# A change to a kernel

A Trainium2 kernel in raw Bass. Each change is traced through the code before it is run; then its result is given, and at the end why.

## The inputs

From the reference program:

~~~python
D_MODEL = 1024
BATCH = 1
SEQ = 1024
DEPTH = 1
N_META = 16
GRID_W = 64
HEAD_DIM = 64
N_Q_HEADS = 8
N_KV_HEADS = 2
GQA_GROUP = N_Q_HEADS // N_KV_HEADS
ATTN_WIDTH = N_Q_HEADS * HEAD_DIM
KV_WIDTH = N_KV_HEADS * HEAD_DIM
FOURIER_GROUPS = 8
FOURIER_GROUP_DIM = 64
FOURIER_WIDTH = FOURIER_GROUPS * FOURIER_GROUP_DIM
MIX_WIDTH = FOURIER_WIDTH + ATTN_WIDTH
IN_WIDTH = 2 * FOURIER_WIDTH + ATTN_WIDTH + 2 * KV_WIDTH + ATTN_WIDTH
SPLIT_POINTS = (FOURIER_WIDTH, 2 * FOURIER_WIDTH, 2 * FOURIER_WIDTH + ATTN_WIDTH,
                2 * FOURIER_WIDTH + ATTN_WIDTH + KV_WIDTH,
                2 * FOURIER_WIDTH + ATTN_WIDTH + 2 * KV_WIDTH)
Q_BLOCK = 128
ROPE_THETA = 10000.0
AXIS_ROT_DIM = HEAD_DIM // 2
AXIS_N_FREQ = AXIS_ROT_DIM // 2
EPS = 1e-6
ATT_HEADS = 8
ATT_WIDTH = ATT_HEADS * HEAD_DIM
CONV_GROUPS = 8
CONV_WIDTH = D_MODEL - ATT_WIDTH
CONV_K = 3
FFN_CONV_K = 3
D_FF = 2816
RMS_EPS = 1e-6
_drawn_inputs = setup_inputs
def setup_inputs(seed=0):
    out = dict(first_inputs(seed))
    for name, value in second_inputs(seed + 1).items():
        if name != "x":
            out[name + "_2"] = value
    return out
def setup_inputs(seed=0):
    import zlib
    import numpy as np
    out = dict(_drawn_inputs(seed))
    spreads = {}
    factors = {'b_fmix': 4.271, 'q_norm_g': 8.0, 'k_norm_g': 8.0}
    for name, (base, spread) in spreads.items():
        noise = np.random.default_rng([zlib.crc32(name.encode()), seed]).standard_normal(out[name].shape)
        drawn = base * np.exp(spread * noise) if base else spread * noise
        out[name] = __import__('jax').numpy.asarray(drawn.astype(out[name].dtype))
    for name, factor in factors.items():
        out[name] = (out[name] * factor).astype(out[name].dtype)
    return out
~~~

## The kernel

This version passes the check below. Parts that the changes do not touch are left out, as marked.

~~~python
from contextlib import ExitStack
import concourse.bass as bass
import numpy as np
from concourse import mybir
F32 = mybir.dt.float32
F32R = mybir.dt.float32r
ALU = mybir.AluOpType
ACT = mybir.ActivationFunctionType
AX = mybir.AxisListType.X
P = 128
D = 1024
KT = D // P
# ... lines 13 to 21 left out
FW = 512
# ... lines 23 to 59 left out
UNIT = 2 * KT * 3
HALF_UNIT = UNIT // 2
COVER = 20
AHEAD = 3 * UNIT + COVER
LAST = 20
# ... lines 65 to 98 left out
def spread(total, parts):
    return [total * (i + 1) // parts - total * i // parts for i in range(parts)]
def stick_tile(i):
    h, t = divmod(i, TT)
# ... lines 103 to 113 left out
def apportion(total, weights):
    bounds = [round(total * sum(weights[:i]) / sum(weights)) for i in range(len(weights) + 1)]
# ... lines 116 to 119 left out
def mix_slices():
    out = [[0, 0, 0] for _ in range(STEPS + 2)]
    for s, size in enumerate(SEGMENTS):
        first = 2 * TT * s - 1 if s else 0
        end = 2 * TT * (s + 1) - 2 if s < 3 else STEPS + 2
        total = UNIT * size - COVER + (HALF_UNIT if s < 3 else -LAST)
        for i, m in zip(range(first, end), apportion(total, [beside_share(i) for i in range(first, end)])):
# ... lines 127 to 185 left out
HT = FT // 2
STEPS_DOWN = 7 * HT
D1, D5, D6, D2, D7, D3, D4 = range(7)
F_BLOCKS = (((0, 0),), ((1, 0), (1, 1)), ((0, 0),), ((0, 1),), ((1, 1),), ((0, 1),), ((1, 1),))
W_BLOCKS = (((0, 0),), ((0, 1),), ((1, 1),), ((1, 0),), ((1, 1), (0, 1)), ((1, 1),), ())
F_SUM_TURN = {D5: 0, D6: 1, D7: 2, D3: 3}
W_SUM_TURN = {D5: 0, D6: 1, D2: 2, D7: 3}
def landed(q, blocks):
    return 16 + 16 * sum(len(blocks[x // HT]) for x in range(q % 4, q + 1, 4))
def f_summed(q):
    return SUMS + HT * F_SUM_TURN[q // HT] + q % HT + 1
def w_summed(q, n):
    return WEIGHT_SUMS + HT * W_SUM_TURN[n] + q % HT + 1
# ... lines 199 to 204 left out
def w_low(q):
    if q < 4:
        return "up_lo", OPERANDS + q + 1
    if q < HT:
        return "up_lo", OPERANDS + 6 + 2 * (q - 4)
    return "dn_w_lo", q - HT + 1
# ... lines 211 to 227 left out
up_in0 up_in1 up_sum up_hi up_lo up_used up_copy up_whole up_bank t_sum t_hi t_lo
dn_mm dn_sq dn_w_lo up_c up_s up_g up_f f_out f_stored
""".split()
def two_block_kernel(nc, a, const, scratch, out):
    ctx = ExitStack()
    with ctx:
        S = {name: ctx.enter_context(nc.semaphore(name)) for name in SEMS}
        TM = tm_signals()
# ... lines 236 to 360 left out
        FSUMS = at("ffn_mid_sums", [P, HT, FW], R1 + 8192)
        GL = at("last_gain", [P, D], R1 + 13824)
        JUNK3 = at("junk3", [P, FW], R1 + 14848)
        WT2 = at("w_down_sums", [P, HT, FW], R1 + 16384)
# ... lines 365 to 367 left out
        WRL = at("w_down_raw", [P, 4, 2 * FW], R2 + 17408)
# ... lines 369 to 411 left out
        def f_source(eng, q):
            n, i = divmod(q, HT)
            if n in F_SUM_TURN:
                eng.wait_ge(S["t_sum"], f_summed(q))
                return down_raw(q)[:, 0:FW] if n == D7 else FSUMS[:, i, :]
            eng.wait_ge(S[f"rows_in{q % 4}"], landed(q, F_BLOCKS))
            return down_raw(q)[:, 0:FW]
        def w_source(eng, q):
            n, i = divmod(q, HT)
            if n in (D5, D6, D7, D4):
                eng.wait_ge(S["up_sum"], w_summed(q, D2 if n == D4 else n))
            else:
                eng.wait_ge(S[f"rows_in{4 + q % 4}"], landed(q, W_BLOCKS))
            return WRL[:, q % 4, 0:FW] if n in (D2, D7, D3) else WT2[:, i, :]
# ... lines 426 to 470 left out
                r = DH * (g % 2)
                sp.dma_start(WBD[r:r + DH, g // 2, r:r + DH], a["w_fmix"][0, g]).then_inc(S["cw_in"], 16)
        @block.sync
        def _(sp):
            sp.dma_start(IDENT[:, :], const["ident"]).then_inc(S["consts"], 16)
            sp.dma_start(GROW[:, :], a["norm_g"][0, :].rearrange("(k p) -> k p", p=P)).then_inc(S["consts"], 16)
            sp.dma_start(XALL[:, 1, :], x_tile(1)).then_inc(S["rows_in1"], 16)
            up = a["w_up_2"][0].rearrange("(k p) n -> p k n", p=P)
            for n, c in enumerate(ORDER):
                if c == 2:
                    small_loads(sp)
                if c == C_BR:
                    sp.wait_ge(S["vh_set"], HEADS)
                    sp.wait_ge(S["vh_hi"], HEADS)
                    for b in range(2):
                        sp.wait_ge(S[f"at_st{b}"], 16 * (PAIRS // 4 * 3 // 2))
                    for f in range(3):
                        sp.dma_start(ATR[:, f, :], scratch["att"][P * f:P * f + P, :]).then_inc(S["as_in"], 16)
                if c == C_BR + 1:
                    sp.wait_ge(S["z_mm"], STEPS)
                    sp.wait_ge(S["cv_st"], 64)
                    for f in range(4):
                        sp.dma_start(CTR[:, f, :], scratch["conv"][P * f:P * f + P, :]).then_inc(S["ct_in"], 16)
                if n >= 2:
                    sp.wait_ge(S["w_split"], n - 1)
                if c >= C_UP:
                    sp.dma_start(WS[:, n % 2, 0:WCH].rearrange("p (k n) -> p k n", k=KT),
                                 up[:, :, (c - C_UP) * FF:(c - C_UP) * FF + P]).then_inc(S[f"w_staged{n % 2}"], 16)
                    continue
                width, parts = w_dram[c]
                for first, src in parts if c else ():
                    size = int(np.prod(src.shape[1:]))
                    dst = WS[:, n % 2, first:first + size]
                    if len(src.shape) == 3:
                        dst = dst.rearrange("p (k n) -> p k n", k=src.shape[1])
                    sp.dma_start(dst, src).then_inc(S[f"w_staged{n % 2}"], 16)
                if c < 2:
                    for t in ((3,), (5, 7))[c]:
                        sp.dma_start(XALL[:, t, :], x_tile(t)).then_inc(S[f"rows_in{t}"], 16)
            for c in range(C_UP + 2, C_UP + 4):
                f, g = divmod(c - C_UP, 2)
                sp.wait_ge(S["w_split"], c - 1)
                sp.dma_start(WS[:, c % 2, 0:WCH].rearrange("p (k n) -> p k n", k=KT),
                             up[:, :, P * f + FF * g:P * f + FF * g + P]).then_inc(S[f"w_staged{c % 2}"], 16)
            def load_pair(m):
                if m == 0:
                    sp.wait_ge(S["w_split"], C_UP + 4)
                elif m == 1:
                    sp.wait_ge(S["w_used"], C_UP + 2)
                else:
                    sp.wait_ge(S["up_lo"], 7 * (m - 1))
                for g in range(2):
                    first = FF * g + P * (CLASSIC + m)
                    dst = RAW2[:, g, :] if m % 2 else WS[:, g, 0:WCH]
                    sp.dma_start(dst.rearrange("p (k n) -> p k n", k=KT), up[:, :, first:first + P])\
                        .then_inc(S[f"up_in{m % 2}"], 16)
            def store_mid(f):
                sp.wait_ge(S["up_f"], f + 2)
                sp.dma_start(scratch["ffn_mid"][P * f:P * f + P, :], FFS[:, f % 2, :]).then_inc(S[f"spill{f % 2}"], 16)
            down = a["w_down_2"][0]
            def load_f(q):
                n, i = divmod(q, HT)
                if q < 2:
                    sp.wait_ge(S["up_lo"], 7 * (FAST - 1))
                elif q < 4:
                    sp.wait_ge(S["up_used"], fast_done(FAST - 1, S3))
                else:
                    sem, value = f_low(q - 4)
                    sp.wait_ge(S[sem], value)
                for x, (h, g) in enumerate(F_BLOCKS[n]):
                    j = i + HT * g
                    sp.wait_ge(S[f"spill{j % 2}"], GATES_OUT + 16 * (j // 2 + 1))
                    sp.dma_start(down_raw(q)[:, FW * x:FW * x + FW], scratch["ffn_mid"][P * j:P * j + P, FW * h:FW * h + FW])\
                        .then_inc(S[f"rows_in{q % 4}"], 16)
            def load_w(q):
                n, i = divmod(q, HT)
                if q < HT:
                    sp.wait_ge(S["up_used"], fast_done(FAST - 1, S1 if q < 8 else S2))
                if q == HT:
                    sp.wait_ge(S["up_lo"], OPERANDS)
                if q >= 4:
                    sem, value = w_low(q - 4)
                    sp.wait_ge(S[sem], value)
                for x, (g, h) in enumerate(W_BLOCKS[n]):
                    j = i + HT * g
                    dst = WT2[:, i, :] if n == D1 else WRL[:, q % 4, FW * x:FW * x + FW]
                    sp.dma_start(dst, down[P * j:P * j + P, FW * h:FW * h + FW]).then_inc(S[f"rows_in{4 + q % 4}"], 16)
            load_pair(0)
            load_pair(1)
            store_mid(0)
            load_pair(2)
            store_mid(1)
            for m in range(3, FAST):
                load_pair(m)
                store_mid(m - 1)
            load_f(0)
            load_f(1)
            store_mid(FT - 3)
            for q in range(4):
                load_w(q)
            store_mid(FT - 2)
            load_f(2)
            load_f(3)
            for q in range(4, 8):
                load_f(q)
                load_w(q)
            store_mid(FT - 1)
            for q in range(8, STEPS_DOWN):
                load_f(q)
                load_w(q)
        @block.gpsimd
        def _(pool):
            def split(c, s, hi, lo, width, staged, free, used="w_used"):
                pool.wait_ge(S[f"w_staged{s}"], staged)
                if free is not None:
                    pool.wait_ge(S[used], free)
                w = width - 8
                pool.tensor_tensor(hi[:, w:width], WS[:, s, w:width], ZERO[:, :], ALU.add)
                pool.tensor_scalar(hi[:, 0:w], WS[:, s, 0:w], 1.0, 0.0, ALU.mult, ALU.add).then_inc(S["w_hi"], 1)
                pool.wait_ge(S["w_hi"], c + 1)
                pool.tensor_tensor(lo[:, 0:width], WS[:, s, 0:width], plain(hi[:, 0:width]),
                                   ALU.subtract).then_inc(S["w_split"], 1)
            pool.memset(ONE[:, 1:2], 1.0).then_inc(S["zero_set"], 1)
            pool.memset(ZERO[:, :], 0.0).then_inc(S["zero_set"], 1)
            pool.wait_ge(S["zero_set"], 2)
            peeled = C_KV + 4
            staged = [0, 0]
            for c in range(peeled):
                staged[c % 2] += 16 * len(w_dram[c][1])
                if c == C_FIN:
                    pool.wait_ge(S["v_chain"], REFINE * 3)
                elif c == C_DFT:
                    pool.wait_ge(S["fold_sum"], 2)
                elif c == C_DFT + 2:
                    pool.wait_ge(S["fold_sum"], 8)
                split(c, c % 2, *slot(c), w_dram[c][0], staged[c % 2], c - 3 if c >= 4 else None)
            pool.wait_ge(S["tm_free"], T_KV)
            pool.memset(plain(VV[:, TT, :, :]), 0.0).then_inc(S["vv_set"], 1)
            pool.memset(plain(VV[:, 0:TT, :, DH:2 * DH]), 1.0).then_inc(S["vv_set"], 1)
            pool.wait_ge(S["vv_set"], 2)
            pool.memset(plain(VV[0:META, TT, :, DH:2 * DH]), 1.0).then_inc(S["vv_set"], 1)
            pool.memset(plain(VV[META_LO:META_LO + META, TT, :, DH:2 * DH]), 1.0).then_inc(S["vv_set"], 1)
            pool.wait_ge(S["vv_set"], 4)
            def run(c_from, c_to, parts):
                whole = (c_to - c_from) // 4 * 4
                if whole:
                    with pool.Fori(0, whole // 4) as i:
                        for k in range(4):
                            c = c_from + k
                            split(i * 4 + c, c % 2, *slot(c), WCH,
                                  i * (32 * parts) + (staged[c % 2] + 16 * parts * (k // 2 + 1)), i * 4 + (c - 3))
                    for x in range(2):
                        staged[x] += 8 * parts * whole
                for c in range(c_from + whole, c_to):
                    staged[c % 2] += 16 * parts
                    split(c, c % 2, *slot(c), WCH, staged[c % 2], c - 3)
            run(peeled, C_OUT + 3, 1)
            pool.wait_ge(S["w_split"], C_OUT + 3)
            def gated(p):
                row, _, buf = pair_place(p)
                b = p // 2
                pool.wait_ge(S["o_bank"], p + 1)
                pool.wait_ge(S[f"gate_in{b % 2}"], 16 * (b // 2 + 1))
                pool.tensor_tensor(OT[row, buf, :], OT[row, buf, :], AG[row, b % 2, PAIR * (p % 2):PAIR * (p % 2) + PAIR],
                                   ALU.mult).then_inc(S["o_out"], 1)
            def gated_lo(p):
                row, col, buf = pair_place(p)
                pool.wait_ge(S["o_hi"], p + 1)
                pool.tensor_tensor(MIXA[row, 1, p // 8, col], OT[row, buf, :], plain(MIXA[row, 0, p // 8, col]),
                                   ALU.subtract).then_inc(S["o_lo"], 1)
            pool.wait_ge(S["pr_t"], KTILES + TT)
            pool.memset(plain(PTM[:, :]), 0.0).then_inc(S["pt_zero"], 1)
            pool.wait_ge(S["pt_zero"], 1)
            for i in range(STEPS):
                t = slice(P * (i % 4), P * (i % 4) + P)
                pool.wait_ge(S["pt_hi"], 3 * i + 3)
                if i >= 7:
                    pool.wait_ge(S["o_out"], (i - 7) // 2 + 1)
                if i >= 10:
                    pool.wait_ge(S["o_lo"], (i - 10) // 2 + 1)
                pool.tensor_scalar(PTM[META_VLO:META_VLO + META, t], plain(PTM[0:META, t]), 1.0, 0.0,
                                   ALU.mult, ALU.add).then_inc(S["pt_meta"], 1)
                pool.wait_ge(S["pt_meta"], i + 1)
                if i == 1:
                    run(C_OUT + 3, C_OUT + 4, 1)
                    pool.wait_ge(S["w_split"], C_OUT + 4)
                if i >= 6 and i % 2 == 0:
                    gated((i - 6) // 2)
                if i >= 9 and i % 2:
                    gated_lo((i - 9) // 2)
            gated(PAIRS - 3)
            gated_lo(PAIRS - 4)
            gated(PAIRS - 2)
            gated_lo(PAIRS - 3)
            gated(PAIRS - 1)
            gated_lo(PAIRS - 2)
            gated_lo(PAIRS - 1)
            run(C_OUT + 4, C_BR, 1)
            run(C_BR, C_OUT2, 2)
            for n in range(C_OUT2, C_UP + 4):
                c = ORDER[n] if n < len(ORDER) else n
                staged[n % 2] += 16
                if c == C_UP + 2:
                    pool.wait_ge(S["nt_xn"], N_A4 + TT)
                if c in (C_UP, C_UP + 1):
                    split(n, n % 2, SIDE[:, c - C_UP, 0, :], SIDE[:, c - C_UP, 1, :], WCH, staged[n % 2], C_OUT2)
                else:
                    split(n, n % 2, *slot(c), WCH, staged[n % 2], c - 3)
            def weight_sums(m):
                if m:
                    pool.wait_ge(S["up_lo"], 7 * m)
                else:
                    pool.wait_ge(S["w_used"], C_UP + 2)
                pool.wait_ge(S[f"up_in{m % 2}"], 32 * (m // 2 + 1))
                a11, a12, a21, a22 = (raw_operand(m, o) for o in (A11, A12, S1, A22))
                s2, s3, s4 = (raw_operand(m, o) for o in (S2, S3, S4))
                pool.tensor_tensor(s3, a11, a21, ALU.subtract).then_inc(S["up_sum"], 1)
                pool.wait_ge(S["up_sum"], 4 * m + 1)
                pool.tensor_tensor(a21, a21, a22, ALU.add).then_inc(S["up_sum"], 1)
                pool.wait_ge(S["up_sum"], 4 * m + 2)
                pool.tensor_tensor(s2, a21, a11, ALU.subtract).then_inc(S["up_sum"], 1)
                pool.wait_ge(S["up_sum"], 4 * m + 3)
                pool.tensor_tensor(s4, a12, s2, ALU.subtract).then_inc(S["up_sum"], 1)
            def operand_lo(m, o):
                hi, lo = fast_slot(o)
                pool.wait_ge(S["up_hi"], fast_done(m, o))
                pool.tensor_tensor(lo, raw_operand(m, o), plain(hi), ALU.subtract).then_inc(S["up_lo"], 1)
            for m in range(FAST):
                weight_sums(m)
                for o in range(7):
                    operand_lo(m, o)
            def down_f_lo(q):
                pool.wait_ge(S["t_hi"], SUMS + q + 1)
                pool.tensor_tensor(FS[:, q % 4, 1, :], f_source(pool, q), plain(FS[:, q % 4, 0, :]),
                                   ALU.subtract).then_inc(S["up_lo"], 1)
            def down_w_lo(q):
                hi, lo = fast_slot(q % 8)
                pool.wait_ge(S["up_hi"], OPERANDS + q + 1)
# ... lines 709 to 717 stand in the diff
            def settle(nt=0, tm=0, fm=0):
                for name, count in (("nt_free", 2 * nt), ("tm_free", tm), ("fm_free", fm)):
                    if count:
                        pe.wait_ge(S[name], count)
            def three(dst, sh, sl, mh, ml, first, last, skip_group_check=False):
                pe.matmul(dst, sh, mh, start=first, stop=False, skip_group_check=skip_group_check)
                pe.matmul(dst, sh, ml, start=False, stop=False, skip_group_check=skip_group_check)
                return pe.matmul(dst, sl, mh, start=False, stop=last, skip_group_check=skip_group_check)
            def transpose_tile(n, n0, first_use, rows=P):
                pe.wait_ge(S["nt_xn"], n + 1)
                if n - first_use >= 2:
                    pe.wait_ge(S["nt_free"], 2 * (n - 1))
                for h in range(2):
                    for k in range(4 * h, 4 * h + 4):
                        ins = pe.transpose(pair_tiles(n % 2)[:, k, 0:rows], XN[first_use][0:rows, n % 2, P * k:P * k + P],
                                           IDENT[0:rows, 0:rows])
                    ins.then_inc(S["nt_mm"], 1)
            def tm_units(t0, units, c0, chunks, ncols, stat, before=None, after=None, follows=False, lead=1,
                         paired=True):
                def part(u, j):
                    n, ins = t0 + u, None
                    if j == 0:
                        if before is not None:
                            before(u)
                        if u >= 4 or follows:
                            pe.wait_ge(S["tm_free"], n - 3)
                    if u == 0:
                        pe.wait_ge(S["w_split"], turn_of(c0 + j) + 1)
                    mh, ml = slot(c0 + j)
                    for q in range(WCH // ncols):
                        k = j * (WCH // ncols) + q
                        sh, sl = stat(u, k)
                        ins = three(PB[0:sh.shape[1], tm_bank(n), 0:ncols], sh, sl, mh[:, q * ncols:(q + 1) * ncols],
                                    ml[:, q * ncols:(q + 1) * ncols], k == 0, k == KT - 1)
                    if u == units - 1:
                        ins.then_inc(S["w_used"], 1)
                    elif j == chunks - 1:
                        ins.then_inc(S["tm_mm"], 1)
                for j in range(chunks):
                    for u in range(lead):
                        part(u, j)
                if after is not None:
                    for u in range(lead):
                        after(u)
                for u in range(lead, units - 2 if paired else units):
                    for j in range(chunks):
                        part(u, j)
                    if after is not None:
                        after(u)
                if not paired:
                    return
                for j in range(chunks):
                    part(units - 2, j)
                    part(units - 1, j)
                if after is not None:
                    after(units - 2)
                    after(units - 1)
            def fm_unit(c, mov, banks, between=None, halves=range(2)):
                pe.wait_ge(S["w_split"], c + 1)
                sh, sl = slot(c)
                for h in halves:
                    for k in range(KT):
                        mh, ml = mov(k, h)
                        ins = three(PB[:, 2 * banks + h, :], sh[:, P * k:P * k + P], sl[:, P * k:P * k + P],
                                    mh, ml, k == 0, k == KT - 1)
                        if h == 1 and k == KT - 1:
                            ins.then_inc(S["w_used"], 1)
                        elif c == C_AGATE + 3 and k == KT - 1:
                            ins.then_inc(S["gate3_half"], 1)
                        if between is not None:
                            between(KT * h + k)
            pe.wait_ge(S["consts"], 32)
            def first_tile(t):
                transpose_tile(N_A1 + FIRST_TILES.index(t), N_A1, N_A1, tokens_of(t)[1])
            def fin_unit(n):
                f, c = FIN[n]
                if c == 0:
                    pe.wait_ge(S["w_split"], C_FIN + f + 1)
                if f == 0 and c:
                    pe.wait_ge(S["nt_free"], 2 * (2 * c + 3))
# ... lines 798 to 947 left out
            def scores(i, parts=range(3)):
                h, t = divmod(i, TT)
# ... lines 950 to 1031 left out
            def mix(count):
                nonlocal at_unit, at_matmul
                for _ in range(count):
                    h, m = divmod(at_matmul, UNIT // 2)
                    k, x = divmod(m, 3)
                    if at_matmul == 0:
                        pe.wait_ge(S["w_split"], C_MIX + at_unit + 1)
                    if m == 0 and at_unit:
                        sem, value = mix_free(at_unit - 1, h)
                        pe.wait_ge(S[sem], value)
# ... lines 1042 to 1201 left out
            def down_tile(q, t):
                n, i = divmod(q, HT)
                bank = (0 if n in (D5, D2, D3) else 4) + t
                if i == 0:
# ... lines 1206 to 1209 left out
                    elif n in (D6, D2):
                        pe.wait_ge(S["up_copy"], PARTS + 4 * (n == D2) + t + 1)
                    else:
                        pe.wait_ge(S["up_whole"], PARTS + {D7: 0, D3: 4, D4: 8}[n] + t + 1)
                sh, sl = (FS[:, q % 4, x, P * t:P * t + P] for x in range(2))
                start = n in (D1, D5, D2, D3)
                return three(PB[:, bank, :], sh, sl, *fast_slot(q % 8), start and i == 0, i == HT - 1,
                             skip_group_check=not start)
            def down_operands(q):
                for sem, value in (f_low(q), w_low(q)):
                    pe.wait_ge(S[sem], value)
            for q in range(STEPS_DOWN - 4):
# ... lines 1222 to 1225 left out
            for t in range(4):
                for q in range(STEPS_DOWN - 4, STEPS_DOWN):
# ... lines 1228 to 1232 left out
                    elif q == STEPS_DOWN - 1:
                        ins.then_inc(S["dn_mm"], 1)
        @block.scalar
        def _(act):
# ... lines 1237 to 1261 left out
            def ready(n):
                name, value = TM[n]
                act.wait_ge(S[name], value)
            for t in (0, TT, 2, 4, 6):
                act.dma_start(XALL[0:tokens_of(t)[1], t, :], x_tile(t)).then_inc(S[f"rows_in{t}"], 16)
# ... lines 1267 to 1273 left out
            def first_square(t):
                rows = tokens_of(t)[1]
                act.wait_ge(S[f"rows_in{t}"], 16)
# ... lines 1277 to 1449 left out
            def load_a_gate(b):
                h, c = divmod(b, 2)
# ... lines 1452 to 1523 left out
            def load_residual(m):
                c, u = divmod(m, TT)
# ... lines 1526 to 1649 left out
            def split_hi(raw, hi, f, loaded, value, done):
                act.wait_ge(S[loaded], value)
                act.activation(hi[:, f, :], raw[:, f, :], ACT.Copy).then_inc(S[done], 1)
# ... lines 1653 to 1712 left out
            def mix_out(m):
                c, u = divmod(m, TT)
# ... lines 1715 to 1758 left out
            def operand_hi(m, o):
# ... lines 1760 to 1763 left out
                if o in SUM_TURN:
                    act.wait_ge(S["up_sum"], 4 * m + SUM_TURN[o])
# ... lines 1766 to 1846 left out
            for q in range(6, STEPS_DOWN):
# ... lines 1848 to 1852 left out
                if q in (HT * (D2 + 1) + 6, HT * (D7 + 1) + 6, HT * (D3 + 1) + 5):
                    n = q // HT - 1
                    turn = {D2: 1, D7: 2, D3: 3}[n]
                    for t in range(4):
                        act.wait_ge(S["up_whole"], PARTS + 4 * turn + t + 1)
                        source, col = {D2: (Y2[:, t, 0:FW], 8 + t), D7: (Y2[:, 4 + t, FW:D], 12 + t),
# ... lines 1859 to 1864 left out
            for t in range(4):
                if t < 3:
                    act.wait_ge(S["dn_mm"], t + 1)
                else:
                    act.wait_ge(S["w_used"], C_DOWN + STEPS_DOWN)
# ... lines 1870 to 1879 left out
        def _(v):
# ... lines 1881 to 1896 left out
            def ready(n):
                name, value = TM[n]
                v.wait_ge(S[name], value)
# ... lines 1900 to 2158 left out
            def residual(m):
                c, u = divmod(m, TT)
# ... lines 2161 to 2293 left out
                v.wait_ge(S["as_hi"], f + 1)
                v.tensor_tensor(ATC[1][:, f, :], ATR[:, f, :], plain(ATC[0][:, f, :]), ALU.subtract).then_inc(S["as_done"], 1)
            for f in range(KT):
                v.wait_ge(S["gl_sig"], f + 1)
                v.wait_ge(S["br_mm"], f + 1)
                v.tensor_tensor(MT[:, 1, :], pair(branch_pair(f, 0)), GLD[:, f % 2, 1, :], ALU.mult).then_inc(S["mg_free"], 1)
                v.wait_ge(S["w_used"], C_BR + f + 1)
                if f:
                    v.wait_ge(S["mr_done"], f)
                v.tensor_tensor(MT[:, 0, :], pair(branch_pair(f, 1)), GLD[:, f % 2, 0, :], ALU.mult).then_inc(S["mg_free"], 1)
                v.wait_ge(S["mg_free"], 2 * f + 2)
                v.tensor_tensor(MT[:, 0, :], MT[:, 0, :], MT[:, 1, :], ALU.add).then_inc(S["mg_t"], 1)
                v.wait_ge(S["mr_hi"], f + 1)
                v.tensor_tensor(MR[:, 1, f, :], MT[:, 0, :], plain(MR[:, 0, f, :]), ALU.subtract).then_inc(S["mr_done"], 1)
            v.wait_ge(S["gains_in"], 64)
            for s in range(TT + LAG):
                if s >= LAG:
                    lo_of_tile(N_A4 + s - LAG, A4, P * (s - LAG))
                refine_pair(s)
                if s < TT:
                    link(v.scalar_tensor_tensor(out=Y[:, s, :], in0=Y[:, s, :], scalar=RX[:, s:s + 1], in1=GP[:, :],
                                                op0=ALU.mult, op1=ALU.mult))
                    v.wait_ge(S[f"res_in{s % 2}"], X1_IN + 16 * (s // 2 + 1))
                    v.tensor_tensor(Y[:, s, :], Y[:, s, :], XRR[:, s % 2, :], ALU.add).then_inc(S["x2_out"], 1)
                if 1 <= s <= TT:
                    t = s - 1
                    normalise(N_A4, t, Y[:, t, :], RX[:, 8 + t:9 + t])
            v.sem_inc(S["up_f"], 1)
            def quarter(k, h, x):
                return plain(A4[:, x, 4 * k:4 * k + 4, FW * h:FW * h + FW])
            def summed(op, x):
                return TRAW[:, op, x, :, :]
            def difference(op, of, less):
                mark(v.tensor_tensor(summed(op, 1), quarter(*of, 0), quarter(*less, 0), ALU.subtract))
                link(v.tensor_tensor(summed(op, 0), quarter(*of, 1), quarter(*less, 1), ALU.subtract))
                v.tensor_tensor(summed(op, 1), summed(op, 1), summed(op, 0), ALU.add).then_inc(S["t_sum"], 1)
            def less_sum(op, of, less, after):
                v.wait_ge(S["t_sum"], after)
                link(v.tensor_tensor(summed(op, 1), quarter(*of, 0), summed(less, 1), ALU.subtract))
                v.tensor_tensor(summed(op, 1), summed(op, 1), quarter(*of, 1), ALU.add).then_inc(S["t_sum"], 1)
            def less_parts(op, of, less):
                mark(v.tensor_tensor(summed(op, 1), quarter(*of, 0), plain(TSUM[:, less, 0, :, :]), ALU.subtract))
                link(v.tensor_tensor(summed(op, 0), quarter(*of, 1), plain(TSUM[:, less, 1, :, :]), ALU.subtract))
                v.tensor_tensor(summed(op, 1), summed(op, 1), summed(op, 0), ALU.add).then_inc(S["t_sum"], 1)
            def sum_lo(n, op):
                v.wait_ge(S["t_hi"], n + 1)
                v.tensor_tensor(TSUM[:, op, 1, :, :], summed(op, 1), plain(TSUM[:, op, 0, :, :]), ALU.subtract).then_inc(S["t_lo"], 1)
            def taps(f, g, source, done):
                w1, w0 = (VEC[:, x, f + FT * g:f + FT * g + 1] for x in (1, 0))
                n = 2 * f + g + 1
                v.wait_ge(S["up_c"], n)
                v.scalar_tensor_tensor(out=UB[:, g, 1:N_TOK], in0=source[:, 0:N_TOK - 1], scalar=w1,
                                       in1=UB[:, g, 1:N_TOK], op0=ALU.mult, op1=ALU.add).then_inc(S["up_s"], 1)
                v.wait_ge(S["up_s"], n)
                v.scalar_tensor_tensor(out=UB[:, g, 2:N_TOK], in0=source[:, 0:N_TOK - 2], scalar=w0,
                                       in1=UB[:, g, 2:N_TOK], op0=ALU.mult, op1=ALU.add).then_inc(S[done], 1)
            def classic_taps(f, g):
                taps(f, g, pair((2 * f + g + 2) % 4), "fm_free")
            def gated_mid(f):
                v.wait_ge(S["up_g"], f + 1)
                if f >= 2:
                    v.wait_ge(S[f"spill{f % 2}"], GATES_OUT + 16 * (f // 2))
                v.tensor_tensor(FFS[:, f % 2, :], UB[:, 0, :], UB[:, 1, :], ALU.mult).then_inc(S["up_f"], 1)
            def whole(m, to, i, sem, value):
                bank = PB[:, quadrants(m)[to], :]
                v.wait_ge(S[sem], value)
                v.tensor_tensor(bank, bank, part_copy(m, i), ALU.add).then_inc(S["up_whole"], 1)
            def down_f_sum(q):
                n, i = divmod(q, HT)
                raw, total = down_raw(q), FSUMS[:, i, :]
                v.wait_ge(S[f"rows_in{q % 4}"], landed(q, F_BLOCKS))
                if n == D5:
                    ins = v.tensor_tensor(total, raw[:, 0:FW], raw[:, FW:2 * FW], ALU.add)
                elif n == D6:
                    sem, value = f_low(q - HT)
                    v.wait_ge(S[sem], value)
                    ins = v.tensor_tensor(total, total, raw[:, 0:FW], ALU.subtract)
                elif n == D7:
                    ins = v.tensor_tensor(raw[:, 0:FW], raw[:, 0:FW], total, ALU.subtract)
                else:
# ... lines 2374 to 2390 stand in the diff
                                ALU.subtract).then_inc(S["t_lo"], 1)
            def down_w_lo(q):
                hi, lo = fast_slot(q % 8)
                v.wait_ge(S["up_hi"], OPERANDS + q + 1)
                v.tensor_tensor(lo, w_source(v, q), plain(hi), ALU.subtract).then_inc(S["dn_w_lo"], 1)
            v.wait_ge(S["x2_stored"], 16 * TT)
            v.wait_ge(S["nt_free"], 2 * (N_A4 + TT))
            difference(0, (0, 1), (0, 0))
            less_sum(1, (1, 1), 0, 1)
            sum_lo(0, 0)
            sum_lo(1, 1)
            classic_taps(0, 0)
            classic_taps(0, 1)
            difference(2, (1, 1), (0, 1))
            gated_mid(0)
            sum_lo(2, 2)
            less_parts(3, (1, 0), 1)
            sum_lo(3, 3)
            classic_taps(1, 0)
            classic_taps(1, 1)
            for m in range(FAST):
                v.wait_ge(S["up_copy"], 4 * m + 1)
                whole(m, (0, 0), 0, "up_used", fast_done(m, A12))
                gated_mid(CLASSIC + m - 1)
                whole(m, (1, 1), 1, "up_copy", 4 * m + 4)
                if m == FAST - 1:
                    down_f_lo(0)
                    down_f_lo(1)
                whole(m, (0, 1), 2, "up_used", fast_done(m, S4))
                if m == FAST - 1:
                    down_f_lo(2)
                    down_f_lo(3)
                whole(m, (1, 0), 3, "up_used", fast_done(m, A22))
                v.wait_ge(S["up_whole"], 4 * m + 4)
                for g in range(2):
                    taps(CLASSIC + m, g, fast_tile(m, g), "up_bank")
            gated_mid(FT - 1)
            def collect(n, t):
                turn = {D6: 0, D2: 1, D7: 2, D3: 3}[n]
                left, right = Y2[:, t, 0:FW], Y2[:, t, FW:D]
                below = Y2[:, 4 + t, FW:D]
                v.wait_ge(S["w_used"], C_DOWN + HT * (n + 1))
                if n == D6:
                    v.wait_ge(S["up_copy"], PARTS + 4 + t + 1)
                    ins = v.tensor_tensor(right, PB[:, 4 + t, :], below, ALU.add)
                elif n == D2:
                    ins = v.tensor_tensor(left, PB[:, t, :], left, ALU.add)
                elif n == D7:
                    v.wait_ge(S["up_whole"], PARTS + t + 1)
                    ins = v.tensor_tensor(below, PB[:, 4 + t, :], below, ALU.add)
                else:
                    ins = v.tensor_tensor(right, PB[:, t, :], right, ALU.add)
                ins.then_inc(S["up_whole"], 1)
            def weigh(m, cols, n):
                v.wait_ge(S["dn_sq"], n)
                mark(v.tensor_tensor(Y2[:, m, cols], Y2[:, m, cols], GL[:, cols], ALU.mult))
            def squares_of(m, count):
                v.tensor_tensor(SS[:, m:m + count], SS[:, m:m + count], SS[:, 8 + m:8 + m + count],
                                ALU.add).then_inc(S["rs_ss"], 1)
            def last(m, cols):
                v.wait_ge(S[f"res_in{m % 2}"], X2_IN + 32 * (m // 4 + 1))
                v.scalar_tensor_tensor(out=Y2[:, m, cols], in0=Y2[:, m, cols], scalar=RSTD[:, m:m + 1],
                                       in1=XF[:, m % 4, cols], op0=ALU.mult, op1=ALU.add).then_inc(S["f_out"], 1)
            lower, upper, every = slice(0, FW), slice(FW, D), slice(0, D)
            v.wait_ge(S["gains_in"], 80)
            for q in range(HT - 1, STEPS_DOWN):
# ... lines 2457 to 2464 stand in the diff
                for n in (D6, D2, D7, D3):
                    if q == HT * (n + 1) + 3:
                        for t in range(4):
                            collect(n, t)
                for t in range(4):
                    if q == HT * (D7 + 1) + 4 + t:
                        weigh(t, lower, t + 1)
                    if q == HT * (D7 + 1) + 8 + t:
                        weigh(4 + t, upper, 4 + t + 1)
                if q == HT * (D3 + 1) + 6:
                    v.wait_ge(S["dn_sq"], 12)
                    squares_of(0, 4)
                if q == HT * (D3 + 1) + 7:
                    for t in range(4):
                        weigh(t, upper, 12)
                if q == HT * (D3 + 1) + 8:
                    refine(P, 0, 4, 1.0 / D, RSTD)
                    v.wait_ge(S["v_chain"], chain[0])
                    last(0, every)
            for m in range(1, 4):
                last(m, every)
            for t in range(4):
                m = 4 + t
                v.wait_ge(S["dn_sq"], 12 + t + 1)
                squares_of(m, 1)
                mark(v.tensor_tensor(Y2[:, m, lower], PB[:, 4 + t, :], GL[:, lower], ALU.mult))
                refine(P, m, 1, 1.0 / D, RSTD)
                v.wait_ge(S["v_chain"], chain[0])
                for cols in (lower, upper) if t == 3 else (every,):
                    last(m, cols)
def weight_chunks(a, const):
    def token_major(w, first, n, order=None):
        per = WCH // n
        v = w.rearrange("(k p) n -> p k n", p=P)
        return [(WCH, [(0, v[:, per * j:per * j + per, first:first + n])]) for j in order or range(KT // per)]
    def feature_tile(w, first):
        return (WCH, [(0, w.rearrange("(k p) n -> p k n", p=P)[:, :, first:first + P])])
    w1, w2 = a["w_in"][0], a["w_in_2"][0]
    out = [feature_tile(w1, P * f) for f in range(4)]
    out += [(2 * HALF, [(0, const["dft_main"][i])]) for i in range(4)]
    out += token_major(w1, 1536, 256)
    out += [feature_tile(w1, FW + P * f) for f in range(4)]
    out += token_major(w1, 1024, FW)
    out += [feature_tile(w1, GATE1 + P * f) for f in range(4)]
    halves = [k // 2 for k in MIX_ORDER[::2]]
    out += token_major(a["w_out"][0], 0, FW, halves) + token_major(a["w_out"][0], FW, FW, halves)
    out += token_major(w2, 1024, FW)
    first = {"q": 0, "k": 512, "cb": 1536, "cc": 2048, "cx": 2560, "ga": 3072, "gc": 4096}
    out += [feature_tile(w2, first[kind] + P * f) for kind, f in MIX]
    branches = [a[k][0].rearrange("(k p) n -> p k n", p=P) for k in ("w_att_branch_2", "w_conv_branch_2")]
    out += [(WCH, [(FW * i, b[:, :, P * f:P * f + P]) for i, b in enumerate(branches)]) for f in range(KT)]
    out += token_major(a["w_out_2"][0], 0, FW) + token_major(a["w_out_2"][0], FW, FW)
    assert len(out) == C_UP
    return out
def constants():
    ident = np.eye(P, dtype=np.float32)
    q, k = np.arange(P)[:, None], np.arange(P)[None, :]
    causal = np.where(k < q, 0.0, NEG).astype(np.float32)
    grid, axis = 64, 16
    j = np.arange(N_TOK)
    row, col = j // grid - (N_TOK // grid) // 2, j % grid - grid // 2
    freqs = 1.0 / (10000.0 ** (np.arange(axis) * 2.0 / (2 * axis)))
    ang = np.concatenate([row[:, None] * freqs, col[:, None] * freqs], axis=-1)
    cos, sin = np.repeat(np.cos(ang), 2, axis=1), np.repeat(np.sin(ang), 2, axis=1)
    sin[:, 0::2] *= -1.0
    rope = np.zeros((P, 2, KTILES, DH), np.float32)
    rope[:, 0, TT] = 1.0
    for t in range(TT):
        rope[:, 0, t], rope[:, 1, t] = cos[P * t:P * t + P], sin[P * t:P * t + P]
    c = np.arange(DH)
    ang = 2 * np.pi * (np.outer(c, c) % DH) / DH
    channel = np.zeros((P, 2, P), np.float32)
    for g in range(2):
        s = slice(DH * g, DH * g + DH)
        channel[s, 0, s], channel[s, 1, s] = np.cos(ang), np.sin(ang)
    main = np.zeros((4, P, 2, HALF), np.float64)
    tail = np.zeros((P, 4, HALF), np.float64)
    for kind in range(2):
        place = np.concatenate([np.arange(HALF) + kind, np.arange(HALF + kind, -1 + kind, -1)])
        for h in range(2):
# ... lines 2545 to 2579 left out
~~~

## The check

Each version is built for the chip and then run in the instruction-level simulator with its race detector on. The run must end, and the outputs must be finite and agree with the reference within bounds. A version can fail by a data race, a semaphore race, a deadlock, NaN or inf, wrong values, a read of memory that it has not written, or a refusal by the build. The simulator fills memory that was never written with NaN and refuses most reads of bytes that still belong to an earlier tile. The race detector takes semaphore waits and drains, with what follows from them, as order. Queue order serves between TensorE's matmuls and transposes, except in the row-tile case below; on another engine it does not order a compute instruction's write after an earlier compute instruction's read, whatever the distance. It also counts as data races, when nothing orders them, two engines on one PSUM bank and 32-partition quadrant, reads included; two matmuls from different row tiles of one tiling mode into one bank and quadrant; and two Pool instructions in which different Q7 cores both read or both write the same 16 partitions, the cores being counted from each operand's start partition. A wait on an engine's compute instruction covers its earlier compute instructions. Most reads of SBUF or PSUM bytes last written under another tensor's name are refused, padding included.

## Change 1, to the kernel above

~~~diff
--- before.py
+++ after.py
@@ -709,9 +709,23 @@
                 pool.tensor_tensor(lo, w_source(pool, q), plain(hi), ALU.subtract).then_inc(S["up_lo"], 1)
             for q in range(4):
                 down_w_lo(q)
+            def down_w_sum(q):
+                n, i = divmod(q, HT)
+                raw, total = WRL[:, q % 4, :], WT2[:, i, :]
+                pool.wait_ge(S[f"rows_in{4 + q % 4}"], landed(q, W_BLOCKS))
+                if n == D7:
+                    ins = pool.tensor_tensor(raw[:, 0:FW], raw[:, 0:FW], raw[:, FW:2 * FW], ALU.subtract)
+                else:
+                    sem, value = w_low(q - HT)
+                    pool.wait_ge(S[sem], value)
+                    ins = pool.tensor_tensor(total, raw[:, 0:FW], total, ALU.subtract)
+                ins.then_inc(S["up_sum"], 1)
             for q in range(4, HT):
                 down_f_lo(q)
                 down_w_lo(q)
+            for q in range(HT, STEPS_DOWN):
+                if q // HT in W_SUM_TURN:
+                    down_w_sum(q)
         @block.tensor
         def _(pe):
             n_nt, n_tm, n_fm = 0, 0, 0
@@ -2374,17 +2388,6 @@
                     v.wait_ge(S["t_sum"], f_summed(HT * D7 + i))
                     ins = v.tensor_tensor(total, raw[:, 0:FW], total, ALU.subtract)
                 ins.then_inc(S["t_sum"], 1)
-            def down_w_sum(q):
-                n, i = divmod(q, HT)
-                raw, total = WRL[:, q % 4, :], WT2[:, i, :]
-                v.wait_ge(S[f"rows_in{4 + q % 4}"], landed(q, W_BLOCKS))
-                if n == D7:
-                    ins = v.tensor_tensor(raw[:, 0:FW], raw[:, 0:FW], raw[:, FW:2 * FW], ALU.subtract)
-                else:
-                    sem, value = w_low(q - HT)
-                    v.wait_ge(S[sem], value)
-                    ins = v.tensor_tensor(total, raw[:, 0:FW], total, ALU.subtract)
-                ins.then_inc(S["up_sum"], 1)
             def down_f_lo(q):
                 v.wait_ge(S["t_hi"], SUMS + q + 1)
                 v.tensor_tensor(FS[:, q % 4, 1, :], f_source(v, q), plain(FS[:, q % 4, 0, :]),
@@ -2457,8 +2460,6 @@
                 if q + 1 < STEPS_DOWN:
                     if (q + 1) // HT in F_SUM_TURN:
                         down_f_sum(q + 1)
-                    if (q + 1) // HT in W_SUM_TURN:
-                        down_w_sum(q + 1)
                 if q >= HT:
                     down_f_lo(q)
                     down_w_lo(q)
~~~

### Trace

1. Hunks, in the diff's order.
 - Pool, after `down_w_lo(3)`: a new `down_w_sum(q)`. It reads `WRL[:, q % 4, :]`, reads and writes `WT2[:, i, :]` (in D7 it writes `WRL` in place), waits on `rows_in4..7` and on `w_low(q - HT)`, and increments `up_sum`.
 - Pool, after the loop `for q in range(4, HT)`: a new loop over q from HT to STEPS_DOWN - 1 that calls it where `q // HT in W_SUM_TURN`.
 - Vector: the definition of `down_w_sum` is deleted.
 - Vector main loop: the call `down_w_sum(q + 1)`, which stood before `down_f_lo(q)` and `down_w_lo(q)`, is deleted.

2. Sizes. D_FF is 2816, so FT is 22, HT is 11 and STEPS_DOWN is 77. `D1, D5, D6, D2, D7, D3, D4 = range(7)` puts D5 at q 11..21, D6 at 22..32, D2 at 33..43 and D7 at 44..54. Those four phases make 44 sums, and the new loop runs exactly q = 11..54 in order.

3. Does `up_sum` keep its meaning? `w_summed` gives WEIGHT_SUMS + 11·turn + i + 1, with turns 0, 1, 2, 3 for D5, D6, D2, D7. Pool first adds 4 per pair in `weight_sums`, then one per sum. Sum 11 gives WEIGHT_SUMS + 1, sum 33 gives WEIGHT_SUMS + 23 and sum 54 gives WEIGHT_SUMS + 44. WEIGHT_SUMS lies in lines left out, but the totals per step are what they were. All increments now come from one engine, so no second incrementer enters.

4. Are the operands legal on Pool? Both inputs and the output are SBUF tiles in `R1` and `R2`, 128 partitions from partition 0, 512 columns. The Trainium skill's page on GPSIMD bars it from PSUM, and none is touched. Every core reads and writes its own 16 partitions.

5. Can Pool's place in its queue deadlock it?
 - First trip, q = 11: `w_low(0)` is `up_lo` at OPERANDS + 1, raised by Pool's own `down_w_lo(0)`, earlier in the queue. For q = 21, `w_low(10)` is OPERANDS + 6 + 12 = OPERANDS + 18. Pool has then added 4 + 2·7 = 18, so the value is reached.
 - q = 22: `w_low(11)` is `dn_w_lo` at 1, from vector's `down_w_lo(11)`, which waits for `up_sum` of sum 11, issued before. The order runs forward.
 - q = 44, D7: `w_low` is not awaited; only `rows_in4` is, at landed(44), which includes both of the blocks ((1,1), (0,1)).
 No cycle appears in the printed lines.

6. Is `WT2` rewritten while still being read?
 - D5 writes `WT2[:, i]` after `w_low(q - 11)`, which is Pool's lo of D1. That instruction waited for `up_hi`, hence for the hi split of the same step, so both readers are done.
 - D6 at q = 22 waits for `dn_w_lo` 1, that is vector's lo of step 11, after its hi.
 - D2 at q = 33 waits for `w_low(22)`, `dn_w_lo` at 12, the lo of D6's first step. Closed.
 - D4 reads `WT2` after `w_summed(q, D2)`, which names sums 33..43. That read is ordered too.

7. Is `WRL` rewritten while a sum still reads it? The refill is `load_w(q + 4)`, which waits for `w_low(q)`, the `dn_w_lo` of vector's `down_w_lo(q)`.
 - D5, q = 11: `w_source` takes the branch `if n in (D5, D6, D7, D4)` and waits for `up_sum` at `w_summed(11, D5)`. Thus `dn_w_lo` 1 follows Pool's sum 11, and `load_w(15)` into slot 3 follows its read.
 - D6 and D7 take the same branch, so their slots are safe too.
 - D2, q = 33: the `else` branch waits only for `S[f"rows_in{4 + q % 4}"]` and returns `WRL[:, q % 4, 0:FW]`. No wait on `up_sum` is made here.

8. Follow D2 further. Pool's sum 33 executes `pool.tensor_tensor(total, raw[:, 0:FW], total, ALU.subtract)` with raw = `WRL[:, 1, :]`. Vector's `down_w_lo(33)` waits for `up_hi` at OPERANDS + 34 and for rows, reads the same slot, and raises `dn_w_lo` to 23. `load_w(37)` waits for exactly that, `w_low(33)` = (`dn_w_lo`, 23), then issues `sp.dma_start` into `WRL[:, 1, 0:FW]`. Before the change the sum stood earlier on vector's own queue, so the wait on the lo covered it. Now the read is on another engine.

9. Does some other path order the refill after Pool's sum 33?
 - `load_f(37)` precedes it on the sync queue and waits for `f_low(33)`, whose definition is left out, plus spill signals; the lo parts of the f operands in these steps are produced by vector from `t_sum`, `t_hi` and `rows_in0..3`, none of them Pool's.
 - The last `up_sum` wait on vector before lo 33 is that of lo 32, at `w_summed(32, D6)`, which covers Pool up to sum 32 only.
 - The hi split's loop is partly left out; the shared `w_source` it would call waits for rows alone in D2.
 - `collect` at q = 36 concerns `w_used` and `up_copy`, signals of TensorE and ScalarE.
 The next `up_sum` wait on vector is at q = 44. Refills 37..47 into the slots of sums 33..43 therefore have no printed order after those sums. The Trainium skill's overview page says the engines run in parallel and synchronise only through semaphores.

10. The same refill seen from Pool: sum 33 waits for rows at landed(33), a minimum, and for `dn_w_lo` 12. Neither stops Pool from lagging behind the refill, after which it would read row block 37. The increments of `rows_in5` for step 37 come after step 33's landing, through vector's own wait, so the wait cannot be met by a partial landing. No semaphore race arises there.

11. Weighing. Deadlock, `up_sum` counts, `WT2` reuse and operand legality all close. What remains open is Pool's D2 read of `WRL[:, q % 4, 0:FW]` against the DMA of `load_w(q + 4)`, first at q = 33. It is unordered in any schedule as far as the printed lines go, even if Pool happens to be quick enough for right values. The forecast is that the race detector reports this write after an unordered read.

Verdict before the run: it fails with a data race (chance of passing: 4 in 100).

### Result

The version failed with a data race.

~~~text
RaceCondition: Single-core race (core 0)
WRITE(w_down_raw_169) without proper synchronization with prior op READ(w_down_raw_169) which is Pool instruction #671, but this WRITE is only synchronized with Pool instructions through #670. The current op is SDMA packets on HWDGE queue of SP (qSPDynamicHW) engines 0,1,2,3,4,5,6,7,8,9,10,11,12,13,14,15 (#270 on engine 0).
Prior Instruction I-2293 :  PL TensorTensor wait:S[dn_w_lo]>=12 out=[dt.float32@w_down_sums_165_set:[[5632, 128], [1, 512]]] in=[dt.float32@w_down_raw_169_set+1024:[[4096, 128], [1, 512]], dt.float32@w_down_sums_165_set:[[5632, 128], [1, 512]]] op=AluOpType.subtract  update:S[up_sum]++1
Current Instruction I-714 :  SP DMACopy wait:S[dn_w_lo]>=23 out=[dt.float32@w_down_raw_169_set+1024:[[4096, 128], [1, 512]]] in=[dt.float32@in_w_down_2_set+1966080:[[1024, 128], [1, 512]]] queue=qSPDynamicHW mode=Copy oob_is_err=True cce_op=AluOpType.bypass single_packet=False ant_dge_precooked=True  update:S[rows_in5]+=16
~~~

## Trying a fix

Steps 7 to 9 found it: I-2293, Pool #671 (`dn_w_lo` >= 12), is sum 33; I-714 (`dn_w_lo` >= 23, `rows_in5`) is the refill of step 37. `load_w` must await D2's sums, refills 37..47; no other phase needs it.

~~~diff
--- before.py
+++ after.py
@@ -552,4 +552,6 @@
                     sem, value = w_low(q - 4)
                     sp.wait_ge(S[sem], value)
+                    if (q - 4) // HT == D2:
+                        sp.wait_ge(S["up_sum"], w_summed(q - 4, D2))
                 for x, (g, h) in enumerate(W_BLOCKS[n]):
                     j = i + HT * g
~~~

Refill 37 now waits for `up_sum` at WEIGHT_SUMS + 23, raised by sum 33; refill 47 waits for WEIGHT_SUMS + 33, raised by sum 43. Each sum needs only rows already issued and an older `dn_w_lo`, so no cycle appears. Pool alone raises `up_sum`, in order. The remaining risk is a left-out line that relied on vector's progress through `up_sum`, which the first message may have hidden. Chance of passing: 88 in 100.

The patched version passed the check.

The run confirms that the race is gone and that no second fault shows in the check; it was not run on a chip. The patch cures the fault: each refill 37..47 now follows the sum that reads its slot. It keeps Pool's sums, and later loads on the sync queue also stand behind that wait. An `up_sum` wait made for D2 alone in the `else` branch of `w_source`, which serves D1 and D3 too, is another place; it was not run.

## Why change 1 failed

The rule comes from the check's text and the Trainium skill's overview page: between an engine and a DMA only semaphore waits or drains, with what follows from them, give order. Before the change vector issued each sum ahead of the matching `down_w_lo` on its own queue, and a wait on an engine's compute instruction covers its earlier compute instructions, so `dn_w_lo` covered the sum's read.

A chip could give wrong values: if Pool lags, it subtracts using the block loaded for step 37, row block 15 of `w_down_2`; not run.

The trace in hindsight. Steps 7 to 9 decided it. The "row block 37" of step 10 is a loose name: the block loaded for step 37 is, by `W_BLOCKS` and the message's source offset, row block 15. Step 9 rested partly on left-out lines (`f_low`, part of the hi split's loop); the message settles that doubt, since nothing ordered the load after the sum. Step 3's WEIGHT_SUMS is unseen too. Step 5's freedom from deadlock and step 6's `WT2` reuse fit the patched version, which passed with the moved sums in place.

To carry over. When a reader of a recycled buffer moves to another engine, check for each phase that the signal guarding the refill still follows that read; here one phase's consumer did not wait for the sum.
